# A change to a kernel

A Trainium2 kernel in raw Bass. Each change is traced through the code before it is run; then its result is given, and at the end why.

## The inputs

From the reference program:

~~~python
D_MODEL = 1024
BATCH = 1
SEQ = 256
DEPTH = 1
DEC_BATCH = 8
DEC_SEQ = 1
PAST_LEN = 2048
PAGE_SIZE = 128
N_META = 16
D_POOL = D_MODEL // 2
N_POOL_GROUPS = 4
POOL_GROUP = D_POOL // N_POOL_GROUPS
POOL_WINDOWS = (2, 4, 8, 16)
POOL_BUF = max(POOL_WINDOWS) - 1
D_CONV = D_MODEL // 2
CONV_WIDTH = 3
CONV_BUF = CONV_WIDTH - 1
D_IN_PROJ = D_POOL + 3 * D_CONV + 2 * D_MODEL
N_EXPERTS = 32
TOP_K = 4
D_FF = D_MODEL
SWIGLU_LIMIT = 7.0
SWIGLU_ALPHA = 1.702
MOE_BLOCK = 128
RMS_EPS = 1e-5
kernel_name = 'hybrid_pool_shortconv_moe_step'
_drawn_inputs = setup_inputs
def setup_inputs(seed: int = 0) -> dict:
    key = jax.random.key(seed)
    ks = jax.random.split(key, 24)
    n = jax.random.normal
    f32 = jnp.float32
    return {
        'x_prompt': n(ks[0], (BATCH, SEQ, D_MODEL), f32),
        'x_sample': n(ks[1], (DEC_BATCH, DEC_SEQ, D_MODEL), f32),
        'state_pool': n(ks[2], (DEPTH, DEC_BATCH, POOL_BUF, D_POOL), f32),
        'state_conv': n(ks[3], (DEPTH, DEC_BATCH, CONV_BUF, D_CONV), f32),
        'meta_tokens': n(ks[4], (N_META, D_MODEL), f32),
        'g_mix': 1.0 + 0.01 * n(ks[5], (DEPTH, D_MODEL), f32),
        'w_in': n(ks[6], (DEPTH, D_MODEL, D_IN_PROJ), f32) * D_MODEL ** -0.5,
        'w_pool_grp': n(ks[7], (DEPTH, N_POOL_GROUPS, POOL_GROUP, POOL_GROUP), f32) * POOL_GROUP ** -0.5,
        'pool_scale': 1.0 + 0.02 * n(ks[8], (DEPTH, D_POOL), f32),
        'w_pool_up': n(ks[9], (DEPTH, D_POOL, D_MODEL), f32) * D_POOL ** -0.5,
        'w_conv': n(ks[10], (DEPTH, CONV_WIDTH, D_CONV), f32) * CONV_WIDTH ** -0.5,
        'w_conv_out': n(ks[11], (DEPTH, D_CONV, D_MODEL), f32) * D_CONV ** -0.5,
        'w_o': n(ks[12], (DEPTH, D_MODEL, D_MODEL), f32) * D_MODEL ** -0.5,
        'g_ffn': 1.0 + 0.01 * n(ks[13], (DEPTH, D_MODEL), f32),
        'w_router': n(ks[14], (DEPTH, D_MODEL, N_EXPERTS), f32) * D_MODEL ** -0.5,
        'b_router': 0.01 * n(ks[15], (DEPTH, N_EXPERTS), f32),
        'w_gu': n(ks[16], (DEPTH, N_EXPERTS, D_MODEL, 2 * D_FF), f32) * D_MODEL ** -0.5,
        'b_gu': 0.01 * n(ks[17], (DEPTH, N_EXPERTS, 2 * D_FF), f32),
        'w_down': n(ks[18], (DEPTH, N_EXPERTS, D_FF, D_MODEL), f32) * D_FF ** -0.5,
        'b_down': 0.01 * n(ks[19], (DEPTH, N_EXPERTS, D_MODEL), f32),
        'g_final': 1.0 + 0.01 * n(ks[20], (D_MODEL,), f32),
    }
def setup_inputs(seed=0):
    import zlib
    import numpy as np
    out = dict(_drawn_inputs(seed))
    spreads = {}
    factors = {'b_gu': 8.0, 'b_down': 8.0, 'g_final': 5.868}
    for name, (base, spread) in spreads.items():
        noise = np.random.default_rng([zlib.crc32(name.encode()), seed]).standard_normal(out[name].shape)
        drawn = base * np.exp(spread * noise) if base else spread * noise
        out[name] = __import__('jax').numpy.asarray(drawn.astype(out[name].dtype))
    for name, factor in factors.items():
        out[name] = (out[name] * factor).astype(out[name].dtype)
    return out
~~~

## The kernel

This version passes the check below. Parts that the changes do not touch are left out, as marked.

~~~python
from contextlib import ExitStack
import concourse.bass as bass
from concourse import mybir
ALU = mybir.AluOpType
ACT = mybir.ActivationFunctionType
AXX = mybir.AxisListType.X
F32 = mybir.dt.float32
F32R = mybir.dt.float32r
BF16 = mybir.dt.bfloat16
I32 = mybir.dt.int32
U32 = mybir.dt.uint32
P = 128
D = 1024
KT = D // P
HALF = 512
CH = HALF // P
META, PROMPT, SAMPLE = 16, 256, 8
TOK = PROMPT + SAMPLE
COLS = META + TOK
# ... lines 20 to 23 left out
SLOTS = 64
# ... lines 25 to 32 left out
WIN_SLOTS = 6
# ... lines 34 to 48 left out
def build(nc, x_prompt, x_sample, state_pool, state_conv, meta_tokens, g_mix, w_in, w_pool_grp, pool_scale,
          w_pool_up, w_conv, w_conv_out, w_o, g_ffn, w_router, b_router, w_gu, b_gu, w_down, b_down, g_final,
          y_prompt, y_sample, new_pool_prompt, new_conv_prompt, new_pool_sample, new_conv_sample):
    with ExitStack() as ctx:
        def sb(name, shape, dt=F32):
            return ctx.enter_context(nc.sbuf_tensor(name, shape, dt))
        def sem(name):
            return ctx.enter_context(nc.semaphore(name))
        with nc.sbuf_tensor("win_low", [P, WIN_SLOTS, 2 * D], F32R) as win_low, \
                nc.sbuf_tensor("win_high", [P, 2, 2 * D], F32R) as win_high, \
                nc.sbuf_tensor("h_high", [P, KT, COLS], F32R) as h_high, \
                nc.sbuf_tensor("values", [P, 10880 - KT * COLS], F32), \
                nc.sbuf_tensor("cb_high", [P, CH, TOK], F32R) as cb_high, \
                nc.sbuf_tensor("pa_low", [P, CH, TOK], F32R) as pa_low, \
                nc.sbuf_tensor("cb_low", [P, CH, TOK], F32R) as cb_low, \
                nc.sbuf_tensor("between", [P, 14336 - 10880 - 3 * CH * TOK], F32), \
                nc.sbuf_tensor("pa_high", [P, CH, TOK], F32R) as pa_high, \
                nc.sbuf_tensor("end_of_ring", [P, 8 * 2 * D - 14336 - CH * TOK], F32), \
                nc.sbuf_tensor("h_low", [P, KT, COLS], F32R) as h_low, \
                nc.sbuf_tensor("rest_of_half", [P, CH * D - KT * COLS], F32), \
                nc.sbuf_tensor("pool_low", [P, CH, D], F32R) as pool_low:
            pass
        with nc.sbuf_tensor("first_slots", [P, 4, 2 * D], F32), \
                nc.sbuf_tensor("wo_high_1", [P, KT, HALF], F32R) as wo_high_1, \
                nc.sbuf_tensor("wo_low_1", [P, KT, HALF], F32R) as wo_low_1, \
                nc.sbuf_tensor("second_slots", [P, 7, 2 * D], F32), \
                nc.sbuf_tensor("m_low", [P, KT, PROMPT], F32R) as m_low, \
                nc.sbuf_tensor("wo_low_0", [P, KT, HALF], F32R) as wo_low_0, \
                nc.sbuf_tensor("wo_high_0", [P, KT, HALF], F32R) as wo_high_0:
            pass
        gu_ring = sb("gu_ring", [P, 2 * KT, 2 * D])
        down_ring = sb("down_ring", [P, KT, D])
        Y = sb("Y", [P, NT, D])
        with nc.sbuf_tensor("m_high", [P, 7, HALF], F32R) as m_high:
            pass
        XP = sb("XP", [P, 7, D], BF16)
        work = sb("work", [P, 2112])
        table = sb("table", [P, E, 2 * NT])
        bias_gu = sb("bias_gu", [P, E, 2, CH, 2])
        ident = sb("ident", [P, P])
        slot_no = sb("slot_no", [P, 2 * SLOTS])
        pick = sb("pick", [P, NT, SLOTS], BF16)
        first_scale = sb("first_scale", [P, 1])
        pick_twice = sb("pick_twice", [P, NT, 2 * SLOTS])
        XgT = sb("XgT", [P, KT, SLOTS])
        with nc.sbuf_tensor("below", [P, P], F32) as below:
            pass
        with nc.sbuf_tensor("junk", [P, 2 * NT * P], BF16) as junk, \
                nc.sbuf_tensor("before_spread", [P, NT * P], F32) as before_spread:
            pass
        spread = sb("spread", [P, NT, P], F32R)
        spread_last = sb("spread_last", [P, NT, P], F32R)
        slot_gate = sb("slot_gate", [P, 1])
        slot_gate_last = sb("slot_gate_last", [P, 1])
        actT = sb("actT", [P, CH, 2, SLOTS])
        with nc.sbuf_tensor("rest_high", [P, HALF], F32) as rest_high, \
# ... lines 105 to 110 stand in the diff
        cur = sb("cur", [P, NT])
        cur_back = sb("cur_back", [P, 2 * NT])
        stat = sb("stat", [P, 4, NT])
        more_sb = sb("more_sb", [P, 1], I32)
        PS = ctx.enter_context(nc.psum_tensor("PS", [P, 8, HALF], F32))
        hgu = work[:, 0:1024]
        sig = work[:, 1024:1536]
        act_last = work[:, HALF:2 * HALF].rearrange("p (j h s) -> p j h s", j=CH, h=2)
        poolT = work[:, 0:480].rearrange("p (c b r) -> p c b r", c=CH, r=PBUF)
        convT = work[:, 480:544].rearrange("p (c b r) -> p c b r", c=CH, r=CBUF)
        tails = sb("tails", [P, CH, TAILS])
        u_cols, cv_cols = tails[:, :, 0:PBUF + SAMPLE], tails[:, :, PBUF + SAMPLE:TAILS]
        scr_a = work[:, 1568:1840]
        scr_b = work[:, 1840:2112]
        x2T = work[:, 0:KT * TOK].rearrange("p (k t) -> p k t", t=TOK)
        down_last = gu_ring[:, 0:4, :].rearrange("p s (k n) -> p (s k) n", k=2)
        down_beside = sb("down_beside", [P, 2, D])
        g_fin_all = gu_ring[:, 4, 0:D]
        low = gu_ring[:, KT:2 * KT, :].rearrange("p k n -> p (k n)")
        uT = low[:, 2240:3360].rearrange("p (k t) -> p k t", t=COLS)
        cT = low[:, 3360:4480].rearrange("p (k t) -> p k t", t=COLS)
        bT = low[:, 4480:5536].rearrange("p (k t) -> p k t", t=TOK)
        cvT = low[:, 5536:6656].rearrange("p (k t) -> p k t", t=COLS)
        gatesT = low[:, 6656:10880].rearrange("p (k t) -> p k t", t=TOK)
        pmT = low[:, 10880:11936].rearrange("p (k t) -> p k t", t=TOK)
        paT = low[:, 11936:12992].rearrange("p (k t) -> p k t", t=TOK)
        cbT = low[:, 12992:14048].rearrange("p (k t) -> p k t", t=TOK)
        mT = low[:, 14336:16384].rearrange("p (k t) -> p k t", t=PROMPT)
        bgu_rows = low[:, 6656:6656 + HALF]
        pool_rows = low[0:SAMPLE * PBUF, 8704:9216]
        conv_rows = low[0:SAMPLE * CBUF, 9216:9728]
        param_rows = low[0:16, 9728:9856]
        g_mix_rows = [work[32 * h:32 * h + 1, 0:HALF] for h in range(2)]
        one_rows = [work[32 * h:32 * h + 1, D:D + P] for h in range(2)]
        g_mix_all = PS[:, 0:2, :].rearrange("p h n -> p (h n)")
        gffn_rows = low[0:2, 9856:9856 + HALF]
        grp = low[:, 14336:14848].rearrange("p (g d) -> p g d", g=CH)
        done_mark = sb("done_mark", [P, 1])
        eps = sb("eps", [P, 1])
        samp_second = sb("samp_second", [SAMPLE, HALF], BF16)
        XN1 = low[:, 10880:13952].rearrange("p (t n) -> p t n", t=NT)
        samp_stage = work[0:SAMPLE, 0:D]
        wr = sb("wr", [P, KT, E])
        br_all = sb("br_all", [P, E])
        bdown_rows = [Y[at:at + E, 2, :] for at in BD_AT]
        GT = [[work[BD_AT[(t + h) % NT]:BD_AT[(t + h) % NT] + E, 1536 + P * h:1536 + P * h + P] for h in range(2)]
              for t in range(NT)]
        rests = {(2, 0): rest_high[:], (2, 1): rest_low[:],
                 (0, 0): actT[:].rearrange("p j h s -> p (j h s)"), (0, 1): XgT[:].rearrange("p k s -> p (k s)"),
                 (1, 0): rest_high[:], (1, 1): rest_low[:]}
        early = [pick_twice[:].rearrange("p t s -> p (t s)"), before_spread[:]]
        taken = [0, 0]
        def route(where, n):
            at = taken[where]
            taken[where] += n
            assert taken[where] <= NT * P
            return early[where][:, at:at + n]
# ... lines 168 to 170 left out
        pick_first = route(1, SLOTS)
# ... lines 172 to 183 left out
        wo_half = [down_ring[:, 0:CH, :].rearrange("p a b -> p (a b)").rearrange("p (k n) -> p k n", k=KT),
# ... lines 185 to 190 left out
        pool_up = down_ring[:, CH:2 * CH, :]
# ... lines 192 to 216 left out
        first_part = sem("first_part")
        first_rest = sem("first_rest")
# ... lines 219 to 246 left out
        pooled = sem("pooled")
        summed = sem("summed")
        m_rounded = sem("m_rounded")
        m_split = sem("m_split")
        wo_rounded = sem("wo_rounded")
        wo_split = sem("wo_split")
        wo_high_read = [sem(f"wo_high_read{h}") for h in range(2)]
        wo_low_read = sem("wo_low_read")
        gated = sem("gated")
        mixed = sem("mixed")
        wo_done = sem("wo_done")
        samp_staged = sem("samp_staged")
        resid = sem("resid")
        x2_turned = sem("x2_turned")
        x2_kept = sem("x2_kept")
        wr_ready = sem("wr_ready")
        counted = sem("counted")
        pick_early = sem("pick_early")
        scale_ready = sem("scale_ready")
        logits_done = sem("logits_done")
        shifted = sem("shifted")
        exped = sem("exped")
        mask_ready = sem("mask_ready")
        ranks = sem("ranks")
        gt_turned = sem("gt_turned")
        gt_kept = sem("gt_kept")
        bias_done = sem("bias_done")
        bias_added = sem("bias_added")
        more_ready = sem("more_ready")
        stored = sem("stored")
        gu_landed = [sem(f"gu_landed{s}") for s in range(KT)]
        beside_landed = sem("beside_landed")
        next_landed = sem("next_landed")
        down_landed = [sem(f"down_landed{h}") for h in range(2)]
        gu_used = sem("gu_used")
        down_used = sem("down_used")
        pick_ready = sem("pick_ready")
# ... lines 284 to 289 stand in the diff
        spread_ready = sem("spread_ready")
        gate_kept = sem("gate_kept")
        up_kept = sem("up_kept")
        gate_turned = sem("gate_turned")
        up_turned = sem("up_turned")
        cur_ready = sem("cur_ready")
        back_ready = sem("back_ready")
        g_biased = sem("g_biased")
        g_ready = sem("g_ready")
        u_biased = sem("u_biased")
        u_ready = sem("u_ready")
        sig_ready = sem("sig_ready")
        gu_product = sem("gu_product")
        act_ready = sem("act_ready")
        high_ready = sem("high_ready")
        low_ready = sem("low_ready")
        scattered = sem("scattered")
        added = sem("added")
        last_landed = [sem(f"last_landed{q}") for q in range(CH)]
        gfin_landed = sem("gfin_landed")
        fin = sem("fin")
        block = ctx.enter_context(nc.Block())
        def h_pieces(h):
            return [h[:, 4 * q:4 * q + 4, META + P * t:META + P * t + P] for t in range(2) for q in range(2)] + \
                [h[:, :, COLS - SAMPLE:COLS], h[:, :, 0:META]]
        def turned_pieces():
            last = PS[:, 3, 0:KT * (SAMPLE + META)].rearrange("p (k t) -> p k t", k=KT)
            return [PS[:, 4 + q, :].rearrange("p (k t) -> p k t", k=CH) for q in range(4)] + \
                [last[:, :, 0:SAMPLE], last[:, :, SAMPLE:SAMPLE + META]]
        def first_column(n):
            return (0, NEAR, META, NEAR)[n // 4] if n < 16 else META
        def z_evacuated(pe, n):
            if n < 12:
                pe.wait_ge(z_kept, n + 1)
            elif n < 16:
                pe.wait_ge(cv_done, n - 11)
            else:
                pe.wait_ge(z_kept, n - 3)
        @block.sync
        def _(sp):
            for t in range(2):
                sp.dma_start(Y[:, t, :], x_prompt[0, P * t:P * t + P, :]).then_inc(x_landed[t], 16)
# ... lines 332 to 354 left out
            def load_first_rows(e, rows, js, signal):
                src = w_down[0, e, 0:HALF, :].rearrange("(p j) n -> p j n", j=CH)
                sp.dma_start(rows, src[:, js, :]).then_inc(signal, 16)
            load_first_rows(0, down_beside[:], slice(0, 2), beside_landed)
# ... lines 359 to 366 left out
                sp.dma_start(gu_ring[:, KT * parity + k, :],
                             w_gu[0, e, HALF * h:HALF * h + HALF, :].rearrange("(p r) n -> p r n", r=CH)[:, r, :]
                             ).then_inc(gu_landed[CH * parity + k // 2], 16)
            def load_gu(e, parity, m):
                h, q = divmod(m, 2)
                src = w_gu[0, bass.ds(e, 1), HALF * h:HALF * h + HALF, :].rearrange("a (p q r) n -> (a p) q (r n)", q=2, r=2)
                sp.dma_start(gu_ring[:, KT * parity + 2 * m:KT * parity + 2 * m + 2, :].rearrange("p s n -> p (s n)"),
                             src[:, q, :]).then_inc(gu_landed[CH * parity + m], 16)
            def load_half(e, parity, h):
                src = w_gu[0, bass.ds(e, 1), HALF * h:HALF * h + HALF, :].rearrange("a (p r) n -> (a p) (r n)", r=CH)
                at = KT * parity + CH * h
                sp.dma_start(gu_ring[:, at:at + CH, :].rearrange("p s n -> p (s n)"), src
                             ).then_inc(gu_landed[CH * parity + 2 * h], 16)
                sp.sem_inc(gu_landed[CH * parity + 2 * h + 1], 16)
            def load_down(e, h, dynamic):
                rows = slice(HALF * h, HALF * h + HALF)
                src = w_down[0, bass.ds(e, 1), rows, :].rearrange("a (p j) n -> (a p) (j n)", j=CH) \
                    if dynamic else w_down[0, e, rows, :].rearrange("(p j) n -> p (j n)", j=CH)
                sp.dma_start(down_ring[:, CH * h:CH * h + CH, :].rearrange("p j n -> p (j n)"), src
                             ).then_inc(down_landed[h], 16)
            load_wo(0)
            load_wo(1)
            load_row(1, 1, 0)
            sp.wait_ge(cb_ready, 4)
            for k in (1, 2):
                load_row(1, 1, k)
            sp.wait_ge(branches, 4)
            for k in (0, 2):
                load_row(0, 0, k)
            sp.wait_ge(branches, 8)
            for k in (1, 3):
                load_row(0, 0, k)
            sp.wait_ge(mixed, 8)
            for k in (3, 4, 5, 6):
                load_row(1, 1, k)
            sp.wait_ge(wo_high_read[0], 1)
            sp.wait_ge(wo_split, 2)
            load_down(0, 1, False)
            sp.wait_ge(wo_done, 3)
            load_first_rows(0, down_ring[:, 2:4, :], slice(2, 4), down_landed[0])
            load_first_rows(1, down_ring[:, 0:2, :], slice(0, 2), next_landed)
            for j in range(2):
                sp.wait_ge(wo_high_read[1], j + 1)
                sp.wait_ge(wo_split, 3 + j)
                load_row(0, 0, 4 + j)
            load_row(1, 1, 7)
            sp.wait_ge(wo_low_read, 1)
            load_row(0, 0, 6)
            sp.wait_ge(wo_done, 5)
            load_row(0, 0, 7)
            def item_down(i, e):
                for h in range(2):
                    sp.wait_ge(down_used, 4 * i + (2 * h - 2))
                    load_down(e, h, True)
            def item_gu(i, e, parity, chunks=range(CH)):
                for m in chunks:
                    sp.wait_ge(gu_used, 8 * i + (2 * m - 14))
                    load_gu(e, parity, m)
            def item_half(i, e, parity, halves=range(2)):
                for h in halves:
                    sp.wait_ge(gu_used, 8 * i + (4 * h - 12))
                    load_half(e, parity, h)
            for k in range(2):
                sp.wait_ge(gu_used, k + 1)
                load_row(2, 0, k)
            item_gu(2, 2, 0, (1, 2, 3))
            item_gu(3, 3, 1)
            sp.wait_ge(down_used, 2)
            load_first_rows(1, down_ring[:, 2:4, :], slice(2, 4), down_landed[0])
            sp.wait_ge(down_used, 4)
            load_down(1, 1, False)
            item_half(4, 4, 0)
            item_down(2, 2)
            with sp.Fori(0, AHEAD - 1) as pair:
                i = sp.snap(2 * pair + 3)
                e1 = sp.snap(2 * pair + 4)
                e2 = sp.snap(2 * pair + 5)
                e3 = sp.snap(2 * pair + 6)
                item_half(i + 2, e2, 1)
                item_down(i, i)
                item_half(i + 3, e3, 0)
                item_down(i + 1, e1)
            first, second = (0,), (1,)
            i = 2 * AHEAD + 1
            item_half(i + 2, i + 2, 1, first)
            item_down(i, i)
            with sp.Fori(0, HALVED) as pair:
                i = sp.snap(2 * pair + (2 * AHEAD + 2))
                e1 = sp.snap(2 * pair + (2 * AHEAD + 3))
                e2 = sp.snap(2 * pair + (2 * AHEAD + 4))
# ... lines 457 to 493 left out
                        item_down(before + 1, e0)
                        item_gu(before + 2, e1, 1)
            sp.wait_ge(gu_used, more * (8 * E) + 8 * (E - 1))
            for q in range(CH):
                h, j = q // 2, 2 * (q % 2)
                sp.dma_start(down_last[:, 2 * q:2 * q + 2, :],
                             w_down[0, E - 1, HALF * h:HALF * h + HALF, :].rearrange("(p j) n -> p j n", j=CH
                                                                                     )[:, j:j + 2, :]
                             ).then_inc(last_landed[q], 16)
            sp.dma_start(g_fin_all, g_final.rearrange("(a n) -> a n", a=1).to_broadcast([P, D])
                         ).then_inc(gfin_landed, 16)
            for t in range(2):
                sp.wait_ge(fin, t + 1)
                sp.dma_start(y_prompt[0, t * P:(t + 1) * P, :], Y[:, t, :]).then_inc(stored, 16)
            sp.wait_ge(fin, 3)
            sp.dma_start(y_sample[:, 0, :], Y[0:SAMPLE, 2, :]).then_inc(stored, 16)
            sp.wait_ge(stored, 16 * 9)
        @block.gpsimd
        def _(pool):
            nc.gpsimd.memset(ident[:], 0.0).then_inc(consts, 1)
            nc.gpsimd.memset(below[:], 1.0).then_inc(consts, 1)
            nc.gpsimd.memset(table[:], -1.0).then_inc(consts, 1)
            nc.gpsimd.iota(scr_a.bitcast(I32)[:, 0:2 * SLOTS], pattern=[[0, 2], [1, SLOTS]], base=0,
                           channel_multiplier=0).then_inc(consts, 1)
            pool.wait_ge(consts, 4)
            nc.gpsimd.memset(table[:, :, NT:2 * NT], 0.0).then_inc(consts, 1)
            nc.gpsimd.affine_select(out=ident[:], in_=ident[:], compare_op=ALU.not_equal, fill=1.0, base=0,
                                    pattern=[[-1, P]], channel_multiplier=1).then_inc(consts, 1)
            nc.gpsimd.affine_select(out=below[:], in_=below[:], compare_op=ALU.is_gt, fill=0.0, base=0,
                                    pattern=[[1, P]], channel_multiplier=-1).then_inc(consts, 1)
            nc.gpsimd.tensor_copy(slot_no[:], scr_a.bitcast(I32)[:, 0:2 * SLOTS]).then_inc(consts, 1)
            def first_chunk(block):
                return block.rearrange("p (k n) -> p k n", k=KT)[:, :, 0:P]
            pool.wait_ge(win_landed[0], 16)
            nc.gpsimd.tensor_copy(first_chunk(win_high[:, 0, :]), first_chunk(gu_ring[:, 0, :])).then_inc(win_first, 1)
            for k in range(KT):
                pool.wait_ge(m_rounded, k + 1)
# ... lines 531 to 536 stand in the diff
                act.dma_start(g_mix_rows[h], g_mix[:, HALF * h:HALF * h + HALF]).then_inc(gmix_landed, 16)
            act.dma_start(Y[0:SAMPLE, 2, :], x_sample[:, 0, :]).then_inc(x_landed[2], 16)
            act.dma_start(Y[SAMPLE:SAMPLE + META, 2, :], meta_tokens).then_inc(x_landed[2], 16)
            nc.scalar.preload_act_table(ACT.Sqrt)
            def sum_squares(t, rows, squares):
                nc.scalar.activation(squares, Y[rows, t, :], ACT.Square,
                                     accum_out=stat[rows, 0, t:t + 1]).then_inc(squared, 1)
            act.wait_ge(dve, 5)
            for t in range(NT):
                rows = slice(0, P if t < 2 else SAMPLE + META)
                act.wait_ge(x_landed[t], 16 if t < 2 else 32)
                sum_squares(t, rows, XN1[rows, t, :])
                act.wait_ge(squared, t + 1)
                nc.scalar.activation(stat[rows, 2, t:t + 1], stat[rows, 0, t:t + 1], ACT.Sqrt, scale=1.0 / D,
                                     bias=eps[rows, :]).then_inc(rooted, 1)
            def by_chunk(block, half):
                return block.rearrange("p (k n) -> p k n", k=KT)[:, :, P * half:P * half + P]
            def round_half(half):
                act.wait_ge(win_landed[0], 16)
                nc.scalar.activation(by_chunk(win_high[:, 0, :], half), by_chunk(gu_ring[:, 0, :], half),
                                     ACT.Copy).then_inc(win_rounded, 1)
            def round_block(b):
                act.wait_ge(win_landed[b % WIN_SLOTS], 16 * (b // WIN_SLOTS + 1))
                if b >= 2:
                    act.wait_ge(z_done, 2 * (b - 2) + 2)
                nc.scalar.activation(win_high[:, b % 2, :], gu_ring[:, b % WIN_SLOTS, :],
                                     ACT.Copy).then_inc(win_rounded, 1)
            def round_up(half):
                act.wait_ge(up_landed, 16)
                nc.scalar.activation(pool_high[:, 2 * half:2 * half + 2, :], pool_up[:, 2 * half:2 * half + 2, :],
                                     ACT.Copy).then_inc(up_rounded, 1)
            def round_convout(half):
                act.wait_ge(convout_landed[half], 16)
                nc.scalar.activation(conv_high[:, half, :], conv_out[:, half, :], ACT.Copy).then_inc(convout_rounded, 1)
            def keep_z(n):
                if n < 12:
                    dst = (uT, cT[:, :, NEAR:COLS], bT)[n // 4]
# ... lines 574 to 633 left out
            def root(n, t, squares):
                rows = slice(0, P if t < 2 else SAMPLE)
# ... lines 636 to 639 left out
            def half_squares(n, t, h):
                rows = slice(0, P if t < 2 else SAMPLE)
                if h:
                    act.wait_ge(meaned, 1 + ORDER.index(t))
                nc.scalar.activation(junk[rows, 0:HALF], Y[rows, t, HALF * h:HALF * h + HALF], ACT.Square,
                                     accum_out=stat[rows, 0, t:t + 1]).then_inc(squared, 1)
            def half_root(n, t):
                rows = slice(0, P if t < 2 else SAMPLE)
# ... lines 648 to 650 left out
            def part(n, t, h):
                rows = slice(0, P if t < 2 else SAMPLE)
                cols = slice(HALF * h, HALF * h + HALF)
                dst = XP[:, t, cols] if t < 2 else XP[0:SAMPLE, 6, cols]
                nc.scalar.activation(dst, Y[rows, t, cols], ACT.Copy, scale=stat[rows, 3, t:t + 1]
                                     ).then_inc(first_part, 1)
            def next_part(n, t, h):
                rows = slice(0, P if t < 2 else SAMPLE)
                cols = slice(HALF * h, HALF * h + HALF)
# ... lines 660 to 671 left out
            act.wait_ge(resid, 1)
# ... lines 673 to 676 left out
            act.wait_ge(resid, 2)
            half_squares(2, 0, 0)
            act.wait_ge(resid, 3)
# ... lines 680 to 683 left out
            act.wait_ge(resid, 4)
# ... lines 685 to 698 left out
            act.wait_ge(resid, 5)
# ... lines 700 to 768 left out
        def _(pe):
            mm = nc.tensor.matmul
            pe.wait_ge(gmix_landed, 32)
            pe.wait_ge(dve, 2)
            for h in range(2):
                last = mm(PS[:, h, :], one_rows[h], g_mix_rows[h], start=True, stop=True)
            last.then_inc(gmix_spread, 1)
            pe.wait_ge(consts, 8)
            def warm(n):
                for _ in range(n):
                    mm(PS[:, 2, 0:P], ident[:], ident[:], start=True, stop=True)
# ... lines 780 to 810 left out
            for n in range(NCHUNK):
# ... lines 812 to 820 left out
                def product(k, part, first, final):
                    w, h = parts[part]
                    return mm(PS[:, n % 4, 0:COLS - lo], w[:, k, P * (n % 2):P * (n % 2) + P], h[:, k, lo:COLS],
# ... lines 824 to 837 left out
                if n == 23:
# ... lines 839 to 841 left out
                    for g in range(CH):
                        mm(PS[:, 4 + g, 0:TOK], grp[:, g, :], pmT[:, g, :], start=True, stop=True
                           ).then_inc(grp_done, 1)
            def branch(n, m, of, weights, values):
                parts = tuple(zip(weights, values))
                for k in range(CH):
                    for part, (w, x) in enumerate(parts):
                        last = mm(PS[:, 4 + n % 4, 0:TOK], of(w, k, m), x[:, k, :],
# ... lines 850 to 869 left out
            def out_highs(t, h, ks=range(KT)):
                for k in ks:
                    pe.wait_ge(wo_rounded, 2 * h + k // 4 + 1)
                    pe.wait_ge(m_rounded, k + 1)
                    mm(PS[:, 2 * t + h, :], m_high_of(k)[:, t, :], wo_high[h][:, k, :], start=(k == 0), stop=False)
                    pe.wait_ge(m_split, k + 1)
                    last = mm(PS[:, 2 * t + h, :], m_low[:, k, P * t:P * t + P], wo_high[h][:, k, :],
                              start=False, stop=False)
                return last
            def out_lows(t, h, ks=range(KT)):
                for k in ks:
                    pe.wait_ge(wo_split, 2 * h + k // 4 + 1)
                    last = mm(PS[:, 2 * t + h, :], m_high_of(k)[:, t, :], wo_low[h][:, k, :], start=False,
# ... lines 883 to 886 left out
            def by_row(rows, t, k):
                m, q = divmod(k, CH)
                return Y[0:rows, t, HALF * m:HALF * m + HALF].rearrange("t (p r) -> t r p", r=CH)[:, q, :]
            def turn_samples():
                for k in range(KT):
                    last = nc.tensor.transpose(PS[:, 4, SAMPLE * k:SAMPLE * k + SAMPLE], by_row(SAMPLE, 2, k),
                                               ident[0:SAMPLE, 0:SAMPLE])
                last.then_inc(x2_turned, 1)
            def turn_rows(t, h):
                for k in range(CH):
                    last = nc.tensor.transpose(PS[:, TURN_BANKS[t][h], P * k:P * k + P], by_row(P, t, CH * h + k),
                                               ident[:])
                last.then_inc(x2_turned, 1)
            def route_rows(t, ks=range(KT)):
                rows = P if t < 2 else SAMPLE
                for k in ks:
                    last = mm(PS[0:rows, LOGIT_BANKS[t], E * t:E * t + 2 * E].rearrange("p (c e) -> p c e", c=2),
# ... lines 904 to 907 left out
            def count(at, lhsT, t, start, stop):
                return mm(PS[:, RANK_BANKS[at] if at < NT else COUNT_BANK, E * at:E * at + E], lhsT, mask_small[:, t, :], start=start, stop=stop)
# ... lines 910 to 914 left out
            def fill_early():
                mm(PS[:, 1, :].rearrange("p (c n) -> p c n", c=CH), ones[:], ones[:].unsqueeze(1).to_broadcast([P, CH, P]),
                   start=True, stop=True)
            def fill(n):
                for _ in range(n):
                    mm(PS[:, 1, :], ones[:], XP[:, 0, 0:HALF], start=True, stop=True)
# ... lines 921 to 925 left out
            for k in range(KT):
                for q in range(4):
                    last = mm(PS[32 * q:32 * q + SAMPLE, 4, 0:256], mT_samp[:, k, :],
# ... lines 929 to 933 left out
            pe.wait_ge(resid, 1)
# ... lines 935 to 942 left out
            pe.wait_ge(resid, 2)
            turn_rows(0, 0)
            out_highs(1, 1, range(2, 4)).then_inc(wo_high_read[1], 1)
            pe.wait_ge(resid, 3)
# ... lines 947 to 950 left out
            pe.wait_ge(resid, 4)
            turn_rows(0, 1)
            out_highs(1, 1, range(6, 8)).then_inc(wo_high_read[1], 1)
            out_lows(1, 1, range(0, 4)).then_inc(wo_low_read, 1)
            pe.wait_ge(x2_kept, 4)
            route_rows(0)
            out_lows(1, 1, range(4, 8))
            route_rows(1, range(0, 4))
            pe.wait_ge(mask_ready, 2)
            count(0, ones[:], 2, True, False)
            count(0, below_small[:], 0, False, True).then_inc(ranks, 1)
            pe.wait_ge(pick_early, 1)
            pe.wait_ge(resid, 5)
            turn_rows(1, 1)
            turn_tails()
            fill_early()
            pe.wait_ge(x2_kept, 5)
            route_rows(1, range(4, 8))
            def first_rows(k):
                return PS[:, FIRST_BANKS[k // CH], SLOTS * (k % CH):SLOTS * (k % CH) + SLOTS]
            def gather_parts(k, parts, first, final, rows=None):
                m, q = divmod(k, CH)
                for n, (part, t) in enumerate(parts):
                    last = mm(rows if rows is not None else PS[:, 5, SLOTS * k:SLOTS * k + SLOTS],
                              XP[:, part, HALF * m:HALF * m + HALF].rearrange("t (p r) -> t r p", r=CH)[:, q, :],
                              pick[:, t, :], start=(first and n == 0), stop=(final and n == len(parts) - 1))
                return last
            pe.wait_ge(third_part, 4)
            pe.wait_ge(pick_early, 2)
            for k in range(KT):
                gather_parts(k, ((0, 0), (2, 0), (4, 0), (6, 2)), k % CH == 0, False, first_rows(k))
            fill_early()
            pe.wait_ge(mask_ready, 3)
            count(1, ones[:], 2, True, False)
            count(1, ones[:], 0, False, False)
            count(1, below_small[:], 1, False, True).then_inc(ranks, 1)
            for n, t in enumerate(ORDER):
                last = count(3, ones[:], t, n == 0, n == NT - 1)
            last.then_inc(counted, 1)
# ... lines 990 to 996 stand in the diff
                pe.wait_ge(mask_ready, 4)
                for t in range(NT):
                    rows = P if t < 2 else SAMPLE
                    last = nc.tensor.transpose(PS[0:E, 4, P * t:P * t + rows], G[0:rows, t, :], ident[0:rows, 0:rows])
                last.then_inc(gt_turned, 1)
            def gather():
                for k in range(KT):
                    last = gather_parts(k, ((0, 0), (2, 0), (4, 0), (1, 1), (3, 1), (5, 1), (6, 2)), True, True)
                last.then_inc(gathered, 1)
            def scatter(t, way=spread, bank=6):
                halves = [(h, slice(SLOTS * h, SLOTS * h + SLOTS)) for h in range(2)]
                for h, rows in halves:
                    mm(PS[:, bank + h, :], way[rows, t, :], y_high[rows, :], start=True, stop=False)
                for h, rows in halves:
                    last = mm(PS[:, bank + h, :], way[rows, t, :], y_low[rows, :], start=False, stop=True)
                last.then_inc(scattered, 1)
            def bias_products(t):
                for h in range(2):
                    last = mm(PS[:, BIAS_BANKS[t] + h, :], GT[t][h],
                              bdown_rows[(t + h) % NT][:, HALF * h:HALF * h + HALF], start=True, stop=True)
                last.then_inc(bias_done, 1)
            def scatter_item(i, t):
                if t == 0:
                    pe.wait_ge(low_ready, i + 1)
                pe.wait_ge(added, 3 * i + (t + 1))
                scatter(t)
            def gate_up(i, u, landed, two_before):
                by_halves = type(i) is int and i == 0
                pe.wait_ge(*((first_half_ready, 1) if by_halves else (xg_ready, i + 1)))
                for k in range(KT):
                    if by_halves and k == CH:
                        pe.wait_ge(xg_ready, 1)
                    if k % 2 == 0:
                        by_row = 16 if k == 0 and u == 0 and two_before is not None else 0
                        pe.wait_ge(gu_landed[CH * u + k // 2], landed + by_row)
                    w = gu_ring[:, KT * u + k, :]
                    for b in range(2):
                        for h in range(2):
                            last = mm(PS[SLOTS * h:SLOTS * h + SLOTS, b, :], XgT[:, k, :],
# ... lines 1036 to 1040 left out
            def way_back(i, bank=4):
# ... lines 1042 to 1044 left out
                for t in range(NT):
                    last = mm(PS[:, bank, NT * P:NT * P + 1], pick_twice[:, t, :], cur_back[:, NT + t:NT + t + 1],
                              start=(t == 0), stop=(t == NT - 1))
                last.then_inc(spread_turned, 1)
            def down(i, weights=down_ring, landed=None, bank=4, before=None, acts=actT[:], beside=False):
# ... lines 1050 to 1053 left out
                for f in range(KT):
# ... lines 1055 to 1059 left out
                    for h in range(2):
                        last = mm(PS[SLOTS * h:SLOTS * h + SLOTS, bank, :], acts[:, f % 4, f // 4, :],
# ... lines 1062 to 1065 left out
                        if f == 1:
                            pe.wait_ge(low_ready, before + 1)
                        scatter(f // 2, spread, LAST_BANKS[f // 2])
            def turn(i):
                pe.wait_ge(gate_kept, i + 1)
                by_j = hgu.rearrange("s (b p j) -> s b j p", b=2, j=CH)
                for j in range(CH):
                    last = nc.tensor.transpose(PS[:, 2, P * j:P * j + P], by_j[:, 0, j, :], ident[:])
                last.then_inc(gate_turned, 1)
                pe.wait_ge(up_kept, i + 1)
                for j in range(CH):
                    last = nc.tensor.transpose(PS[:, 3, P * j:P * j + P], by_j[:, 1, j, :], ident[:])
                last.then_inc(up_turned, 1)
            def item(i, u, landed, before=None, two_before=None, biases=False):
                gate_up(i, u, landed, two_before)
                if before is not None:
                    way_back(before)
                if biases:
                    pe.wait_ge(gt_kept, 2 * NT + 2)
                    pe.wait_ge(late_landed, 80)
                    bias_products(0)
                    pe.wait_ge(gate_kept, i + 1)
                    pe.wait_ge(up_kept, i + 1)
                    bias_products(1)
                pe.wait_ge(pick_ready, i + 2)
                gather()
                if biases:
                    pe.wait_ge(bias_added, 1)
                    bias_products(2)
                if before is not None:
                    down(before, beside=(type(before) is int and before == 0))
                turn(i)
            gate_up(0, 0, 32, None)
            turn_gates()
            pe.wait_ge(pick_ready, 2)
            pe.wait_ge(third_part, 6)
            gather()
            turn(0)
            item(1, 1, 32, 0, biases=True)
            pe.wait_ge(next_landed, 16)
            pe.wait_ge(bias_added, NT)
            pe.wait_ge(more_ready, 1)
            more = pe.value_load(more_sb[0:1, 0:1], min_val=0, max_val=ROUNDS - 1)
            with pe.Fori(0, more * (E // 2) + (E // 2 - 2)) as pair:
                item(2 * pair + 2, 0, 16 * pair + 48, 2 * pair + 1, 2 * pair)
                item(2 * pair + 3, 1, 16 * pair + 48, 2 * pair + 2, 2 * pair + 1)
            def from_end(n):
                return more * E + (E - n)
            last, before, two_before = from_end(1), from_end(2), from_end(3)
            landed = more * (8 * E) + (8 * E + 16)
            item(before, 0, landed, two_before, from_end(4))
            gate_up(last, 1, landed, two_before)
            way_back(before)
            turn(last)
            down(before)
            way_back(last, 5)
            pe.wait_ge(added, more * (3 * E) + (3 * (E - 3) + 4))
            down(last, down_last, last_landed, 5, before, act_last)
            pe.wait_ge(low_ready, last + 1)
            for t in range(NT):
                pe.wait_ge(added, more * (3 * E) + (3 * (E - 2) + t + 2))
                scatter(t, spread_last, LAST_BANKS[t])
        @block.vector
        def _(v):
            tt, ts, stt = nc.vector.tensor_tensor, nc.vector.tensor_scalar, nc.vector.scalar_tensor_tensor
            count = [0]
            def step(ins):
                count[0] += 1
                ins.then_inc(dve, 1)
                v.wait_ge(dve, count[0])
            def mark(ins):
                count[0] += 1
                ins.then_inc(dve, 1)
            def done():
                v.wait_ge(dve, count[0])
            for h in range(2):
                mark(nc.vector.memset(one_rows[h], 1.0))
            mark(nc.vector.memset(stat[:], 1.0))
            mark(nc.vector.memset(eps[:], EPS))
# ... lines 1145 to 1158 left out
            for t in range(NT):
                rows = slice(0, P if t < 2 else SAMPLE + META)
# ... lines 1161 to 1164 left out
                stt(XN1[rows, t, :], Y[rows, t, :], stat[rows, 3, t:t + 1], g_mix_all[rows, :], ALU.mult,
# ... lines 1166 to 1182 left out
            def up_rest(half):
                v.wait_ge(up_rounded, half + 1)
                rows = slice(2 * half, 2 * half + 2)
# ... lines 1186 to 1279 left out
            def wo_rest(h, j):
                v.wait_ge(wo_done, 1)
                v.wait_ge(wo_rounded, 2 * h + j + 1)
                ks = slice(4 * j, 4 * j + 4)
                tt(wo_low[h][:, ks, :], wo_half[h][:, ks, :], wo_high[h][:, ks, :].bitcast(F32), ALU.subtract
                   ).then_inc(wo_split, 1)
            def residual(t, h):
                if t < 2:
                    v.wait_ge(wo_done, 2 * h + t + 2)
                    cols = slice(HALF * h, HALF * h + HALF)
                    tt(Y[:, t, cols], PS[:, 2 * t + h, :], Y[:, t, cols], ALU.add).then_inc(resid, 1)
                else:
                    v.wait_ge(samp_staged, 4)
                    tt(Y[0:SAMPLE, 2, :], samp_stage, Y[0:SAMPLE, 2, :], ALU.add).then_inc(resid, 1)
            def half_mean(n, t):
                rows = slice(0, P if t < 2 else SAMPLE)
                v.wait_ge(squared, NT + (1, 3, 4)[n])
                ts(stat[rows, 1, t:t + 1], stat[rows, 0, t:t + 1], 1.0 / D, EPS, ALU.mult, ALU.add).then_inc(meaned, 1)
            def norm(n, t):
                rows = slice(0, P if t < 2 else SAMPLE)
# ... lines 1300 to 1302 left out
            def keep_rest(n, t, h):
                rows = slice(0, P if t < 2 else SAMPLE)
                cols = slice(HALF * h, HALF * h + HALF)
                src = XP[:, t, cols] if t < 2 else XP[0:SAMPLE, 6, cols]
                v.wait_ge(first_part, n + 1)
                stt(rests[(t, h)][rows, :], Y[rows, t, cols], stat[rows, 3, t:t + 1], src, ALU.mult, ALU.subtract
                    ).then_inc(first_rest, 1)
            def keep_third(n, t, h):
                rows = slice(0, P if t < 2 else SAMPLE)
                cols = slice(HALF * h, HALF * h + HALF)
# ... lines 1313 to 1322 left out
            def top_mask(n, t):
                rows = slice(0, P if t < 2 else SAMPLE)
# ... lines 1325 to 1332 left out
            def place(t):
                rows = slice(0, P if t < 2 else SAMPLE)
# ... lines 1335 to 1381 left out
            stt(pick_first, slot_no[:, 0:SLOTS], PS[:, RANK_BANKS[1], E:E + 1],
                first_scale[:].to_broadcast([P, SLOTS]), ALU.is_equal, ALU.mult).then_inc(pick_ready, 1)
            def keep_gathered(count):
                v.wait_ge(gathered, count)
# ... lines 1386 to 1390 left out
            for h, (wait, signal) in enumerate(((first_gathered, first_half_ready), (gathered, xg_ready))):
                ks = slice(CH * h, CH * h + CH)
# ... lines 1393 to 1401 left out
            def make_pick(i):
                nc.vector.tensor_copy(cur[:], of_expert(i)[:, 0:NT]).then_inc(cur_ready, 1)
                v.wait_ge(cur_ready, i)
                v.wait_ge(gathered, i)
# ... lines 1406 to 1425 left out
            for t in range(NT):
                rows = slice(0, P if t < 2 else SAMPLE)
# ... lines 1428 to 1438 left out
            def add_rows(i, t, bank=6):
                rows = slice(0, P if t < 2 else SAMPLE)
                v.wait_ge(scattered, 3 * i + (t + 1))
                tt(Y[rows, t, :].rearrange("p (h n) -> p h n", h=2), PS[rows, bank:bank + 2, :],
                   Y[rows, t, :].rearrange("p (h n) -> p h n", h=2), ALU.add).then_inc(added, 1)
            def add_bias(t):
                rows = slice(0, P if t < 2 else SAMPLE)
                v.wait_ge(bias_done, t + 1)
                tt(Y[rows, t, :].rearrange("p (h n) -> p h n", h=2), PS[rows, BIAS_BANKS[t]:BIAS_BANKS[t] + 2, :],
                   Y[rows, t, :].rearrange("p (h n) -> p h n", h=2), ALU.add).then_inc(bias_added, 1)
# ... lines 1449 to 1514 left out
            for t in range(NT):
                rows = slice(0, P if t < 2 else SAMPLE)
# ... lines 1517 to 1519 left out
                stt(Y[rows, t, :], Y[rows, t, :], stat[rows, 3, t:t + 1], g_fin_all[rows, :], ALU.mult,
# ... lines 1521 to 1543 left out
~~~

## The check

Each version is built for the chip and then run in the instruction-level simulator with its race detector on. The run must end, and the outputs must be finite and agree with the reference within bounds. A version can fail by a data race, a semaphore race, a deadlock, NaN or inf, wrong values, a read of memory that it has not written, or a refusal by the build. The simulator fills memory that was never written with NaN and refuses most reads of bytes that still belong to an earlier tile. The race detector takes semaphore waits and drains, with what follows from them, as order. Queue order serves between TensorE's matmuls and transposes, except in the row-tile case below; on another engine it does not order a compute instruction's write after an earlier compute instruction's read, whatever the distance. It also counts as data races, when nothing orders them, two engines on one PSUM bank and 32-partition quadrant, reads included; two matmuls from different row tiles of one tiling mode into one bank and quadrant; and two Pool instructions in which different Q7 cores both read or both write the same 16 partitions, the cores being counted from each operand's start partition. A wait on an engine's compute instruction covers its earlier compute instructions. Most reads of SBUF or PSUM bytes last written under another tensor's name are refused, padding included.

## Change 1, to the kernel above

~~~diff
--- before.py
+++ after.py
@@ -105,6 +105,10 @@
                 nc.sbuf_tensor("rest_low", [P, HALF], F32) as rest_low:
             pass
         tail_rows = rest_high
+        with nc.sbuf_tensor("dealt_rows_0", [P, HALF], F32) as dealt_rows_0, \
+                nc.sbuf_tensor("dealt_rows_1", [P, HALF], F32) as dealt_rows_1:
+            pass
+        dealt_rows = (dealt_rows_0, dealt_rows_1)
         y_high = sb("y_high", [P, HALF], F32R)
         y_low = sb("y_low", [P, HALF], F32R)
         params = sb("params", [P, 32])
@@ -284,6 +288,7 @@
         twice_ready = sem("twice_ready")
         first_gathered = sem("first_gathered")
         first_half_ready = sem("first_half_ready")
+        rows_dealt = sem("rows_dealt")
         gathered = sem("gathered")
         xg_ready = sem("xg_ready")
         spread_turned = sem("spread_turned")
@@ -531,6 +536,11 @@
                 nc.gpsimd.tensor_tensor(out=m_low[:, k, :].rearrange("p (t n) -> p t n", t=2),
                                         in0=mT[:, k, :].rearrange("p (t n) -> p t n", t=2),
                                         in1=m_high_of(k).bitcast(F32), op=ALU.subtract).then_inc(m_split, 1)
+            for h in range(2):
+                pool.wait_ge(resid, 3 + 2 * h)
+                nc.gpsimd.tensor_copy(dealt_rows[h][:].rearrange("t (r p) -> t r p", r=CH),
+                                      Y[:, 1, HALF * h:HALF * h + HALF].rearrange("t (p r) -> t r p", r=CH)
+                                      ).then_inc(rows_dealt, 1)
         @block.scalar
         def _(act):
             for h in range(2):
@@ -990,7 +1000,9 @@
             fill(FILL[0])
             pe.wait_ge(pick_ready, 1)
             for k in range(KT):
-                last = mm(first_rows(k), by_row(P, 1, k), pick_first, start=False, stop=(k % CH == CH - 1))
+                pe.wait_ge(rows_dealt, k // CH + 1)
+                last = mm(first_rows(k), dealt_rows[k // CH][:, P * (k % CH):P * (k % CH) + P], pick_first,
+                          start=False, stop=(k % CH == CH - 1))
                 if k % CH == CH - 1:
                     last.then_inc((first_gathered, gathered)[k // CH], 1)
             def turn_gates():
~~~

### Trace

1. Hunks in order.
 - Hunk 1: two [P, 512] F32 names, `dealt_rows_0` and `dealt_rows_1`, opened and closed in a `with ... pass` between `tail_rows = rest_high` and `y_high = sb(...)`.
 - Hunk 2: a new semaphore, `rows_dealt`.
 - Hunk 3: after the `m_split` loop, Pool waits for `resid` 3 and then 5, copies `Y[:, 1, half]` permuted into `dealt_rows[h]`, and increments `rows_dealt`.
 - Hunk 4: the t=1 matmuls of the first gather wait for `rows_dealt` 1 (k 0..3) or 2 (k 4..7). They take a contiguous 128-column slice of `dealt_rows` as stationary operand instead of `by_row(P, 1, k)`.

2. Addresses of hunk 1. Each name is 512 × 4 = 2048 bytes per partition. Call the base after `actT` X. `rest_high` takes X and `rest_low` takes X+2048, and both are closed at `pass`. `dealt_rows_0` then takes X and `dealt_rows_1` X+2048, also closed. `y_high` then takes X and `y_low` X+2048. No space is added, so no sum is needed. Three names now share each slot: `rest_high`/`dealt_rows_0`/`y_high` and `rest_low`/`dealt_rows_1`/`y_low`. `tail_rows` is a fourth user of the first slot.

3. Is the permutation right? The output view `"t (r p) -> t r p"` with r=4 puts element (r, p) at column 128r + p. The input view `"t (p r) -> t r p"` takes it from column 4p + r.
 - k=0: columns 0..127 hold Y columns 0, 4, ..., 508, as `by_row(P, 1, 0)` does.
 - k=3: columns 384..511 hold 3, 7, ..., 511.
 - k=7: `dealt_rows[1]` at 384..511 holds half 1, remainder 3.

 This matches `by_row`'s `[:, q, :]` in every trip. Values would be unchanged.

4. Operand legality. Pool reads and writes SBUF only, F32 to F32, both from partition 0, so each Q7 core stays on its own 16 partitions and the two copies do not cross cores. The stationary operand stays F32, [128, 128], and `pick_first` is untouched. The PSUM start and stop flags are the same as before. Nothing here is refused.

5. Is the source ready at `resid` 3 and 5? The printed waits give PE `turn_rows(0, 0)` after 2, `turn_rows(0, 1)` after 4 and `turn_rows(1, 1)` after 5. `residual` waits for `wo_done` 2h+t+2, which is 2, 3, 4, 5 for (0,0), (1,0), (0,1), (1,1). With the samples first, increment 3 is (1,0) and 5 is (1,1). Both halves of `Y[:, 1, :]` are therefore final when copied.

6. Could the new waits hang? Pool reaches them after eight `m_split` trips that the passing code completes. `resid` reaches 5 without help from `rows_dealt`. PE's `rows_dealt` wait asks for at most 2, and the loop gives 2 increments. No cycle appears, and only Pool increments the semaphore.

7. Is `Y[:, 1]` overwritten while Pool still reads? Its next printed writers, `add_bias(1)` and `add_rows`, wait for `bias_done` or `scattered`, which PE increments only after it waited for `rows_dealt` 2. That closes the write after read.

8. Can Pool's write of `dealt_rows_0` meet the sample rests? `rests` has `(2, 0): rest_high[:], (2, 1): rest_low[:]`. `keep_rest` writes rows 0..7 on VectorE after `first_part`, and later steps consume them before `third_part` reaches 4. Pool's only condition is `pool.wait_ge(resid, 3)`, which covers VectorE instructions up to `residual(1, 0)`. It says nothing about a ScalarE read of the rest, nor about VectorE work issued after that residual. The calls for the samples are left out. They may all lie before `residual(1, 0)`, but ScalarE's block between `resid` 1 and 2 is four lines long, and the sample parts are not needed until PE's `third_part` 4, after `resid` 5. If any access falls later, it meets Pool's write with nothing between them.

9. Does the same slot serve t=1? Yes: `(1, 0): rest_high[:], (1, 1): rest_low[:]`, over all 128 partitions. `keep_rest(n, 1, h)` waits only for `first_part`, which rests on row 1's full scale and so on `resid` 5. VectorE has no printed wait for `rows_dealt`. Pool's second copy starts from that same `resid` 5, so Pool's write of `dealt_rows_1` and VectorE's write of `rest_low` can run side by side. The only order back to VectorE is through PE, by `first_gathered` and `gathered`.

 If the t=1 rests stand before those waits, it is an unordered double write, and PE would then read `dealt_rows` bytes last written as `rest_*`. If they stand after, PE's increment closes it. PE asks for `third_part` 6 only before the later `gather()`, so both placements are possible; the calls are left out.

10. What of `tail_rows = rest_high`? PE runs `turn_tails()` after `resid` 5, well before the first gather's t=1 matmuls. The evacuation into `tail_rows` and its store are left out. An evacuation on ScalarE or VectorE soon after `turn_tails` writes the bytes of `dealt_rows_0` while Pool's copy has been released since `resid` 3 and PE's read is still to come behind `pick_ready` 1. Neither engine has a printed wait for `rows_dealt`. Passing therefore needs the tails, as well as the t=1 rests, to be held behind the first gather.

11. `y_high` and `y_low` are written only for an expert's down result, after `gate_up(0)` and so after `first_gathered` and `gathered`. That pair of names is safe against the dealt rows, so the hazard is confined to the `rest_*` and `tail_rows` users.

12. Weighing. Permutation, counts, residual readiness and legality close. The slot does not: Pool enters it on `resid` alone, while sample rests, t=1 rests and tail rows use the same 4 KiB around that moment. For a pass, all sample reads must finish before `residual(1, 0)`, and both the tails and the t=1 rests must come after the first gather, although no added wait enforces any of this. Pool's write against a VectorE or ScalarE access of `rest_high` is the likeliest first report, as a data race. A refused read under another tensor's name is the second candidate. The deciding calls are not printed, so a pass remains possible; the riskiest access would then be Pool's write into `rest_high`'s bytes. The forecast is a data race.

Verdict before the run: it fails with a data race (chance of passing: 27 in 100).

### Result

The version failed with a data race.

~~~text
RaceCondition: Single-core race (core 0)
WRITE(rest_high) without proper synchronization with prior op WRITE(dealt_rows_0) which is Pool instruction #23, but this WRITE is only synchronized with Pool instructions through #22.
Prior Instruction I-754 :  PL TensorCopy wait:S[resid]>=3 out=[dt.float32@dealt_rows_0_set:[[512, 128], [1, 512]]] in=[dt.float32@Y_set+1024:[[3072, 128], [1, 4], [4, 128]]]  update:S[rows_dealt]++1
Current Instruction I-3981 : DVE TensorScalarPtr wait:S[first_part]>=1 out=[dt.float32@rest_high_set:[[512, 8], [1, 512]]] in=[dt.float32@Y_set+2048:[[3072, 8], [1, 512]], dt.float32@stat_set+11:[[12, 8], [1, 1]], dt.bfloat16@XP_set+6144:[[7168, 8], [1, 512]]] op0=AluOpType.mult reverse0=False op1=AluOpType.subtract reverse1=False apply_transpose=False is_tensor_scalar_addr=False is_scalar_tensor_tensor=True is_tensor_tensor_scan=False negate_second_output=False  update:S[first_rest]++1
~~~

## Trying a fix

Step 8 found it: Pool instruction #23, released by `resid` 3, writes `dealt_rows_0`, and VectorE's eight-row write of `rest_high`, behind `first_part` 1, is unordered against it. Steps 9 and 10 name the same slip as possible for the t=1 rests and tail rows, so both halves are moved.

~~~diff
--- before.py
+++ after.py
@@ -106,8 +106,5 @@
             pass
         tail_rows = rest_high
-        with nc.sbuf_tensor("dealt_rows_0", [P, HALF], F32) as dealt_rows_0, \
-                nc.sbuf_tensor("dealt_rows_1", [P, HALF], F32) as dealt_rows_1:
-            pass
-        dealt_rows = (dealt_rows_0, dealt_rows_1)
+        dealt_rows = (work[:, 0:HALF], work[:, HALF:2 * HALF])
         y_high = sb("y_high", [P, HALF], F32R)
         y_low = sb("y_low", [P, HALF], F32R)
@@ -537,7 +534,8 @@
                                         in0=mT[:, k, :].rearrange("p (t n) -> p t n", t=2),
                                         in1=m_high_of(k).bitcast(F32), op=ALU.subtract).then_inc(m_split, 1)
+            pool.wait_ge(counted, 1)
             for h in range(2):
                 pool.wait_ge(resid, 3 + 2 * h)
-                nc.gpsimd.tensor_copy(dealt_rows[h][:].rearrange("t (r p) -> t r p", r=CH),
+                nc.gpsimd.tensor_copy(dealt_rows[h].rearrange("t (r p) -> t r p", r=CH),
                                       Y[:, 1, HALF * h:HALF * h + HALF].rearrange("t (p r) -> t r p", r=CH)
                                       ).then_inc(rows_dealt, 1)
~~~

`work[:, 0:1024]` holds `x2T` columns until `route_rows(1, range(0, 4))`; the `counted` increment follows that on PE. Its next printed user, `hgu`, follows `gate_up(0)`, hence PE's reads of the dealt rows. PE signals `counted` before it waits for `rows_dealt`, so no cycle forms, and no space is added. The risks are a left-out routing scratch in `work`, or a left-out earlier increment of `counted`. Both look unlikely, so a pass is favoured. Chance of passing: 85 in 100.

The patched version passed the check.

The run confirms that the move ends the reported race; the patched version was not run on a chip. It cures the fault: the block leaves every `rest_*` name. The price is that Pool's first copy no longer starts at `resid` 3 but after `counted`, behind `mask_ready` 3. PE waits for `resid` 5 before that, so both kept `resid` waits are redundant. That `work` is free in between rests partly on left-out lines, as the forecast admits.

## Why change 1 failed

The rule is in the check: between VectorE and Pool only semaphore waits and drains, with what follows from them, make order, and sharing an address makes none. Before the change PE read `Y` directly and no Pool instruction wrote these bytes. A chip would likely be harmed (not run): the Trainium skill's architecture page calls unsynchronised access to the same memory a real hazard, and either the samples' rests or rows 0..7 of the dealt block can be lost.

The trace in hindsight. Step 8 decided it. Its placement of the sample calls rested on left-out lines, and the message settles it for this write: had VectorE issued it before `residual(1, 0)`, Pool's wait for `resid` 3 would have covered it. Step 12 is false in "all sample reads must finish before `residual(1, 0)`": for `rest_low` the limit is `resid` 5, that is `residual(1, 1)`, since `3 + 2 * h` is 5 for h=1. Steps 9 and 10 rest on left-out calls for the t=1 rests and the tails; the first result leaves both open, and the patched version has neither overlap, since the block moved to `work`. Step 11 also leans on unseen writers of `y_high`.

To carry over. When a change puts a new buffer over bytes shared by other names, list every user of those bytes and find, for each pair of accesses of which at least one writes, what orders them: between engines that is a semaphore wait or a drain, with what follows from it; a wait for the new buffer's input does not order the other users of its bytes, except those that the increment it waits for covers.
